# A change to a kernel

A Trainium2 kernel in raw Bass. Each change is traced through the code before it is run; then its result is given, and at the end why.

## The inputs

From the reference program:

~~~python
D_MODEL = 1024
BATCH = 1
SEQ = 512
DEPTH = 2
HEAD_DIM = 64
N_DIFF_HEADS = 8
DIFF_QK_DIM = 32
N_NA_HEADS = 8
DIFF_QK_W = N_DIFF_HEADS * 2 * DIFF_QK_DIM
DIFF_V_W = N_DIFF_HEADS * HEAD_DIM
NA_W = N_NA_HEADS * HEAD_DIM
MIX_WIDTH = DIFF_V_W + NA_W
IN_PROJ_W = 2 * DIFF_QK_W + DIFF_V_W + 3 * NA_W
GRID_W = 64
NA_WIN_H = 8
NA_WIN_W = 16
T5_BUCKETS = 32
T5_MAX_EXACT = 8
T5_MAX_DIST = 128
Q_BLOCK = 128
PEER_HEADS = 8
PEER_N_KEYS = 128
PEER_N_EXPERTS = PEER_N_KEYS * PEER_N_KEYS
PEER_KEY_DIM = 256
PEER_TOPK = 16
PEER_CHUNK = 128
LN_EPS = 1e-5
NEG_INF = -1e30
kernel_name = "hymba_diff_natten_peer_deepnorm_encoder"
_drawn_inputs = setup_inputs
def setup_inputs(seed: int = 0) -> dict:
    key = jax.random.key(seed)
    ks = jax.random.split(key, 20)
    beta = (8 * DEPTH) ** -0.25
    nrm = jax.random.normal
    x = nrm(ks[0], (BATCH, SEQ, D_MODEL), jnp.float32)
    col_scale = jnp.concatenate([jnp.ones((2 * DIFF_QK_W,), jnp.float32),
                                 jnp.full((DIFF_V_W,), beta, jnp.float32),
                                 jnp.ones((2 * NA_W,), jnp.float32),
                                 jnp.full((NA_W,), beta, jnp.float32)])
    w_in = nrm(ks[1], (DEPTH, D_MODEL, IN_PROJ_W), jnp.float32) * (D_MODEL ** -0.5) * col_scale
    w_out = nrm(ks[2], (DEPTH, MIX_WIDTH, D_MODEL), jnp.float32) * (MIX_WIDTH ** -0.5) * beta
    lam_q1 = nrm(ks[3], (DEPTH, DIFF_QK_DIM), jnp.float32) * 0.1
    lam_k1 = nrm(ks[4], (DEPTH, DIFF_QK_DIM), jnp.float32) * 0.1
    lam_q2 = nrm(ks[5], (DEPTH, DIFF_QK_DIM), jnp.float32) * 0.1
    lam_k2 = nrm(ks[6], (DEPTH, DIFF_QK_DIM), jnp.float32) * 0.1
    diff_norm_g = 1.0 + 0.02 * nrm(ks[7], (DEPTH, HEAD_DIM), jnp.float32)
    t5_bias = 0.1 * nrm(ks[8], (T5_BUCKETS, N_DIFF_HEADS), jnp.float32)
    na_rpb = 0.1 * nrm(ks[9], (DEPTH, N_NA_HEADS, 2 * NA_WIN_H - 1, 2 * NA_WIN_W - 1), jnp.float32)
    ln1_g = 1.0 + 0.02 * nrm(ks[10], (DEPTH, D_MODEL), jnp.float32)
    ln1_b = 0.02 * nrm(ks[11], (DEPTH, D_MODEL), jnp.float32)
    peer_wq = nrm(ks[12], (DEPTH, D_MODEL, PEER_HEADS * PEER_KEY_DIM), jnp.float32) * (D_MODEL ** -0.5)
    peer_keys = nrm(ks[13], (DEPTH, 2, PEER_N_KEYS, PEER_KEY_DIM // 2), jnp.float32) * ((PEER_KEY_DIM // 2) ** -0.5)
    peer_u = nrm(ks[14], (DEPTH, PEER_N_EXPERTS, D_MODEL), jnp.float32) * (D_MODEL ** -0.5)
    peer_v = nrm(ks[15], (DEPTH, PEER_N_EXPERTS, D_MODEL), jnp.float32) * beta
    ln2_g = 1.0 + 0.02 * nrm(ks[16], (DEPTH, D_MODEL), jnp.float32)
    ln2_b = 0.02 * nrm(ks[17], (DEPTH, D_MODEL), jnp.float32)
    return {"x": x, "w_in": w_in, "w_out": w_out, "lam_q1": lam_q1, "lam_k1": lam_k1,
            "lam_q2": lam_q2, "lam_k2": lam_k2, "diff_norm_g": diff_norm_g, "t5_bias": t5_bias,
            "na_rpb": na_rpb, "ln1_g": ln1_g, "ln1_b": ln1_b, "peer_wq": peer_wq,
            "peer_keys": peer_keys, "peer_u": peer_u, "peer_v": peer_v,
            "ln2_g": ln2_g, "ln2_b": ln2_b}
def setup_inputs(seed=0):
    import zlib
    import numpy as np
    out = dict(_drawn_inputs(seed))
    spreads = {}
    factors = {'na_rpb': 3.254}
    for name, (base, spread) in spreads.items():
        noise = np.random.default_rng([zlib.crc32(name.encode()), seed]).standard_normal(out[name].shape)
        drawn = base * np.exp(spread * noise) if base else spread * noise
        out[name] = __import__('jax').numpy.asarray(drawn.astype(out[name].dtype))
    for name, factor in factors.items():
        out[name] = (out[name] * factor).astype(out[name].dtype)
    return out
~~~

## The kernel

This version passes the check below. Parts that the changes do not touch are left out, as marked.

~~~python
import math
from contextlib import ExitStack
import concourse.bass as bass
from concourse import mybir
F32 = mybir.dt.float32
F32R = mybir.dt.float32r
U32 = mybir.dt.uint32
ALU = mybir.AluOpType
ACT = mybir.ActivationFunctionType
AX_X = mybir.AxisListType.X
P = 128
D = 1024
T = 512
DEPTH = 2
DC = D // P
TT = T // P
HD = 64
QK = 32
NDH = 8
NNH = 8
NH = NDH + NNH
GW = 64
GR = T // GW
WIN_H, WIN_W = 8, 16
BUCKETS, MAX_EXACT, MAX_DIST = 32, 8, 128
# ... lines 26 to 28 left out
PH = 8
NK = 128
TOPK = 16
# ... lines 32 to 39 left out
TC = GW // TT
TBW = T + (TT - 1) * TC
CB = 8
TB = TC // CB
# ... lines 44 to 46 left out
DRS = 2 * WIN_H - 1
RPW = GW
KC = TC + WIN_W
NKEYS = KC * GR
FIRST_COL = (0, TC - WIN_W // 2, 2 * TC - WIN_W // 2, GW - KC)
EDGE = (0, 1, 1, 2)
SPAN = KC + TC
RPL = TC
RPC = NNH * DRS * RPW + GR * RPW
UNITS = TT * NH
MAPS = 2 * NDH
PARTS = 2 * DIFF_TILES
EG = 2
NG = NK // EG
GT = 4
GU = 8
NR = 16
TD = T - P
# ... lines 65 to 77 left out
    half = BUCKETS // 2
# ... lines 79 to 96 left out
def column_tokens(t, n, g):
    return at(t, (n * TC + g * CB) * D, [[GW * D, GR], [D, CB], [1, D]])
def block_rows(g):
    return slice(g * (P // TB), (g + 1) * (P // TB))
def at(t, offset, ap):
    return bass.AP(t.tensor, offset, ap)
# ... lines 103 to 120 left out
        self.landed = [sem(f"g_landed{i}") for i in range(RING)]
# ... lines 122 to 132 left out
    row = tail.ring[j % RING][:, :]
# ... lines 134 to 140 left out
class Mem:
    def __init__(self, nc, ctx):
        self.nc, self.ctx = nc, ctx
    def sb(self, name, shape, dt=F32):
        return self.ctx.enter_context(self.nc.sbuf_tensor(name, shape, dt))
    def bank(self, name):
        return self.ctx.enter_context(self.nc.psum_tensor(name, [P, 512], F32))
# ... lines 148 to 154 left out
class Chain:
    def __init__(self, sem, eng):
        self.sem, self.eng, self.n = sem, eng, 0
    def done(self, ins):
# ... lines 159 to 168 left out
def transpose_x(nc, x, ident, bank, xt_done):
    for n in range(2 * TT):
        tt = n // 2
# ... lines 172 to 175 left out
def x_high(nc, act, bank, xh, xt_done, xh_done, parts):
    for n in parts:
        _, cs, ts = x_part(n)
        act.wait_ge(xt_done, n + 1)
        nc.scalar.copy(xh[:, cs, ts], bank[n][:, :].rearrange("p (c t) -> p c t", c=4)).then_inc(xh_done, 1)
def x_low(nc, dve, bank, xh, xl, xh_done, xl_done, parts):
    for n in parts:
        _, cs, ts = x_part(n)
# ... lines 184 to 198 left out
def setup(nc, a, per):
    with ExitStack() as ctx:
# ... lines 201 to 204 left out
        bank = [m.bank(f"t5_bank{i}") for i in range(2)]
        s = lambda name: ctx.enter_context(nc.semaphore(name))
        zeroed, made, tabled, x_in, widened, product = (
            s("s_zeroed"), s("s_made"), s("s_tabled"), s("s_x_in"), s("s_widened"), s("s_product"))
        block = ctx.enter_context(nc.Block("setup"))
        @block.sync
        def _(sp):
# ... lines 212 to 221 stand in the diff
            nc.gpsimd.memset(per["mhalf"][:, :], -0.5).then_inc(made, 1)
            nc.gpsimd.iota(per["iota"][:, :], [[1, NK]], base=0, channel_multiplier=0,
                           allow_small_or_imprecise_dtypes=True).then_inc(made, 1)
            pool.wait_ge(zeroed, 1)
            nc.gpsimd.affine_select(out=per["ident"][:, :], in_=per["ident"][:, :], compare_op=ALU.not_equal,
                                    fill=1.0, base=0, pattern=[[-1, P]], channel_multiplier=1).then_inc(made, 1)
        @block.tensor
        def _(pe):
            pe.wait_ge(widened, 1)
            for i in range(2):
                nc.tensor.matmul(bank[i][:, :], wide[:, :, :].rearrange("b h n -> b (h n)"),
                                 onehot[:, i * 512:(i + 1) * 512], start=True, stop=True).then_inc(product, 1)
        @block.vector
        def _(dve):
            dve.wait_ge(tabled, 32)
            nc.vector.tensor_copy(wide[:, :, :], table[:, :, None].to_broadcast([BUCKETS, NDH, REPS]))\
                .then_inc(widened, 1)
            for i in range(2):
                dve.wait_ge(product, i + 1)
                nc.vector.tensor_copy(per["t5_vec"][:, i * 512:(i + 1) * 512], bank[i][:, :])
            dve.wait_ge(made, 3)
            nc.vector.tensor_reduce(per["halves"][:, :], per["ident"][:, :].rearrange("p (n c) -> p n c", n=2),
                                    AX_X, ALU.add)
def mixed_order(lead):
    diff, near = list(range(NDH)), list(range(NDH, NH))
# ... lines 247 to 252 left out
def project(nc, l, a, per, diff, qkv, tb, lam, sem, t5_scratch, rpb_scratch, parts_scratch):
# ... lines 254 to 258 left out
    BANKS = 8
    IN_W = IN_BLOCKS * BW
    HB = BW // 2
    HALVES = 2 * IN_BLOCKS
    with ExitStack() as ctx:
# ... lines 264 to 268 left out
        bank = [m.bank(f"p_bank{b}") for b in range(BANKS)]
# ... lines 270 to 277 left out
        block = ctx.enter_context(nc.Block("project"))
        @block.sync
        def _(sp):
            def load(j):
                src = at(a["w_in"], l * (D * IN_W) + j * HB, [[IN_W, P], [P * IN_W, DC], [1, HB]])
                if j >= 2:
                    sp.wait_ge(lo_done, j - 1)
                sp.dma_start(raw[j % 2][:, :, :], src).then_inc(loaded[j % 2], 16)
            load(0)
            load(1)
            for i, n in enumerate(("lam_q1", "lam_k1", "lam_q2", "lam_k2")):
                sp.dma_start(lqk[:, i, :], at(a[n], l * QK, [[0, P], [1, QK]])).then_inc(par_in, 16)
            sp.dma_start(lcon[:, :], at(a["c_lam"], l * 2, [[0, P], [1, 2]])).then_inc(par_in, 16)
# ... lines 291 to 405 left out
        def _(pe):
# ... lines 407 to 433 left out
def attend(nc, l, a, per, diff, qkv, tb, lam, sem, rpb_scratch, parts_scratch):
    x, ident = per["x"], per["ident"]
    qd, kd = diff
    _, _, dv, nqT, nkT, nv = qkv
    _, _, gd, ls = lam
    neglam = ls[:, 5:6]
    with ExitStack() as ctx:
# ... lines 441 to 443 left out
        wo = m.sb("w_out_half", [P, DC, D // 2])
        nb_raw = wo[:, :, :].rearrange("p c f -> p (c f)")[:, 0:NNH * GR * SPAN]\
            .rearrange("p (h r c) -> p h r c", h=NNH, r=GR)
        wo_end = tb[:, 0:DC * (D // 2)].rearrange("p (c f) -> p c f", c=DC)
        lnp = m.sb("ln1_params", [P, 2, D])
        qn = m.sb("q_na_rows", [P, 4, 2, P])
        PB = 3
        s = [m.sb(f"probs{i}", [P, 2, T]) for i in range(PB)]
        mx = [m.sb(f"rowmax{i}", [P, 2]) for i in range(PB)]
        wT = [m.sb(f"probsT{i}", [P, TT, P]) for i in range(2)]
# ... lines 454 to 456 left out
        cat = m.sb("heads_out", [P, NH, HD])
        ms = m.sb("heads_ms", [P, 2, NDH])
        catT = m.sb("heads_outT", [P, DC, P])
        sq = catT[:, 0:DC // 2, :].rearrange("p c (h d) -> p (c h) d", d=HD)
# ... lines 461 to 476 stand in the diff
        squared, centred, spread = sem("a_squared"), sem("a_centred"), sem("a_spread")
        cat_done, cat_turned, cat_moved, hid, x_done = (
            sem("a_cat"), sem("a_cat_turned"), sem("a_cat_moved"), sem("a_hid"), sem("a_x"))
        o_read = [sem(f"a_o_read{i}") for i in range(2)]
        own = sem("a_dve")
        block = ctx.enter_context(nc.Block("attend"))
# ... lines 483 to 494 stand in the diff
            return head(u) < NDH
# ... lines 496 to 503 stand in the diff
            return (qt + i) % 2
        def with_tails(unit, tail, slots):
            for u in range(UNITS + 2 * NH):
                if u < UNITS + BEHIND:
                    unit(u)
                for qt in range(TT):
                    for piece, slot in slots.items():
                        if qt * NH + slot == u:
                            tail(qt, piece)
        @block.sync
        def _(sp):
            def load_q(qt, g):
# ... lines 516 to 524 stand in the diff
                    if head(u) % 2 == 1 and u + NH < UNITS:
                        sp.wait_ge(scored, before + n)
# ... lines 527 to 537 stand in the diff
                src = at(rpb_scratch, h * DRS * RPW + (GR - 1) * RPW + RPL - 1, [[RPC, P], [RPW, GR], [1, SPAN]])
# ... lines 539 to 548 stand in the diff
            def place(qt, g):
                nc.gpsimd.tensor_tensor(qn[:, g, :, :], nqT[:, g, None, qt * P:(qt + 1) * P].to_broadcast([P, 2, P]),
                                        per["halves"][:, :, None].to_broadcast([P, 2, P]), ALU.mult)\
                    .then_inc(placed, 1)
# ... lines 553 to 559 stand in the diff
                    pool.wait_ge(rms_asked, qt + 1)
                    nc.gpsimd.tensor_tensor(ms[:, 1, :], ms[:, 0, :], per["mhalf"][:, 0:NDH],
                                            ALU.pow).then_inc(rms_done, 1)
                if piece == "spread":
# ... lines 564 to 568 left out
            def masked(edge, hs, n):
                first = (2 - edge) * (WIN_W // 2)
                by_block = lambda t: t.rearrange("p r (g c) -> p g r c", c=CB)
# ... lines 572 to 576 left out
            for h in range(NNH):
                pool.wait_ge(nb_in[h], 16)
                masked(0, slice(h, h + 1), 1).then_inc(nb_ready, 1)
            for edge in (1, 2):
                for h in range(0, NNH, 2):
                    ins = masked(edge, slice(h, h + 2), 2)
                ins.then_inc(nb_ready, 1)
            with_tails(unit, tail, POOL_SLOTS)
        @block.scalar
        def _(act):
# ... lines 587 to 604 stand in the diff
                if u >= BEHIND:
                    move(u - BEHIND)
            def tail(qt, piece):
                if piece == "square":
                    act.wait_ge(o_read[0], qt + 1)
                    if qt >= 1:
                        act.wait_ge(spread, qt)
                    nc.scalar.activation(sq, cat[:, 0:NDH, :], ACT.Square).then_inc(squared, 1)
                if piece in ("turn_na", "turn_diff"):
                    i = 0 if piece == "turn_diff" else 1
                    act.wait_ge(cat_turned, 2 * qt + (2 - i))
                    dst = catT[:, 4 * i:4 * i + 4, :].rearrange("p a b -> p (a b)")
# ... lines 617 to 620 left out
                    else:
                        if qt >= 1:
                            act.wait_ge(spread, qt)
                        nc.scalar.copy(dst, tail_bank(qt, 0)[:, :]).then_inc(cat_moved, 1)
                if piece == "spread":
                    act.wait_ge(centred, qt + 1)
                    nc.scalar.activation(catT[:, :, :].rearrange("p a b -> p (a b)"), x[:, qt, :], ACT.Square,
                                         bias=mv[:, 0:1], accum_out=mv[:, 1:2]).then_inc(spread, 1)
            with_tails(unit, tail, ACT_SLOTS)
        @block.vector
        def _(dve):
            chain = Chain(own, dve)
            def maxima(u):
# ... lines 634 to 642 stand in the diff
                        by_block = lambda t: t
                    else:
                        dve.wait_ge(nb_ready, h - NDH + 1 if qt == 0 else NNH + EDGE[qt])
# ... lines 646 to 654 stand in the diff
                dve.wait_ge(expd, u + 1)
                zz, h = z[u // NH % 2], head(u)
                chain.done(nc.vector.reciprocal(cf[:, 0:1], zz[:, 1, h:h + 1]))
                chain.wait()
                chain.done(nc.vector.scalar_tensor_tensor(cf[:, 1:2], cf[:, 0:1], neglam, zz[:, 0, h:h + 1],
                                                          ALU.mult, ALU.mult))
                chain.wait()
                nc.vector.scalar_tensor_tensor(s[u % PB][:, 0, :], s[u % PB][:, 1, :], cf[:, 1:2],
                                               s[u % PB][:, 0, :], ALU.mult, ALU.add).then_inc(mixed, 1)
# ... lines 664 to 668 left out
            def tail(qt, piece):
                d = cat[:, 0:NDH, :]
                xt = x[:, qt, :]
                if piece in ("read_diff", "read_na"):
# ... lines 673 to 679 left out
                    ins = nc.vector.tensor_tensor(cat[:, hs, :], O[i][:, :].rearrange("p (h d) -> p h d", h=NDH),
# ... lines 681 to 688 left out
                if piece == "gain":
                    dve.wait_ge(rms_done, qt + 1)
                    nc.vector.tensor_tensor(d, d, ms[:, 1, :, None].to_broadcast([P, NDH, HD]),
                                            ALU.mult).then_inc(cat_done, 1)
# ... lines 693 to 699 stand in the diff
                if piece == "add_1":
                    dve.wait_ge(x_done, 2 * (qt + 1))
                    nc.vector.tensor_scalar(mv[:, 0:1], st[:, 0:1], st[:, 1:2], -1.0 / D, ALU.add,
                                            ALU.mult).then_inc(centred, 1)
                if piece == "spread":
                    dve.wait_ge(spread, qt + 1)
                    nc.vector.tensor_scalar(rs[:, 0:1], mv[:, 1:2], 1.0 / D, EPS, ALU.mult,
                                            ALU.add).then_inc(pow_asked, 1)
                if piece == "norm":
                    dve.wait_ge(ln_in, 32)
# ... lines 710 to 716 left out
        def _(pe):
            def scores(u):
                qt, h = u // NH, head(u)
                n, before = maps(u)
                if h % 2 == 0:
                    if is_diff(u):
                        pe.wait_ge(qd_in[h // 2], 64 * (qt + 1))
# ... lines 724 to 754 stand in the diff
                v, first = (dv, 0) if is_diff(u) else ((nv, nv2, nv2, nv)[qt], (0, 0, 1, 2)[qt])
                if v is nv2:
                    pe.wait_ge(nv2_in, 32)
                n = chunks(u)
# ... lines 759 to 762 left out
            def unit(u):
# ... lines 764 to 770 left out
                if u < UNITS:
                    turn(u)
            def tail(qt, piece):
                if piece in ("turn_na", "turn_diff"):
                    i = 0 if piece == "turn_diff" else 1
# ... lines 776 to 782 stand in the diff
                        pe.wait_ge(o_read[1], qt + 1)
                        if qt >= 1:
                            pe.wait_ge(x_done, 2 * qt)
                    for k in range(4):
                        f = 4 * i + k
# ... lines 788 to 808 stand in the diff
    WQ_W = PH * 2 * P
    SETS = 2 * TT
    BLOCKS = GB
# ... lines 812 to 816 left out
    with ExitStack() as ctx:
        m = Mem(nc, ctx)
        raw, wh, wl = stream.raw, stream.hi, stream.lo
        hid = [m.sb(f"r_hid{s}", [P, EG, TD]) for s in range(2)]
        base = m.sb("layer_base", [P, 1])
        place = m.sb("g_place", [P, 2, HK])
        keys = m.sb("keysT", [P, 2, NK])
# ... lines 824 to 828 left out
        rank = m.sb("place_rank", [P, TOPK])
# ... lines 830 to 840 left out
        bank = [m.bank(f"r_bank{i}") for i in range(8)]
# ... lines 842 to 846 left out
        turned, moved, base_in = sem("r_turned"), sem("r_moved"), sem("r_base")
        ranked, placed, offset, looked = sem("r_ranked"), sem("r_placed"), sem("r_offset"), sem("r_looked")
        block = ctx.enter_context(nc.Block("route"))
        @block.sync
        def _(sp):
            def load(n):
                if n < PH:
                    src = at(a["peer_wq"], l * (D * WQ_W) + n * 2 * P, [[WQ_W, P], [P * WQ_W, DC], [1, 2 * P]])
                else:
                    src = u_group(a, l, n - PH)
                if n >= 2:
                    sp.wait_ge(lo_done, n - 1)
                sp.dma_start(raw[n % 2][:, :, :], src).then_inc(loaded[n % 2], 16)
            def store(g):
                sp.wait_ge(t_moved, 2 * (PH + g + 1))
                sp.dma_start(hidden_group(hidden_scratch, g), hid[g % 2][:, :, :]).then_inc(hid_out[g % 2], 16)
# ... lines 863 to 866 left out
            sp.dma_start(base[:, :], at(a["c_base"], l, [[0, P], [1, 1]])).then_inc(base_in, 16)
# ... lines 868 to 875 left out
        def _(act):
            def split(n):
# ... lines 878 to 880 left out
                nc.scalar.copy(wh[n % 2][:, :, :], raw[n % 2][:, :, :]).then_inc(hi_done, 1)
# ... lines 882 to 892 left out
            def move_s(n):
                act.wait_ge(s_done, n + 1)
                dst = sc[n // 2][:, :, :].rearrange("p (t f) k -> p t f k", f=2)[:, :, n % 2, :]
# ... lines 896 to 1012 left out
        def _(pool):
            def split(n):
                pool.wait_ge(hi_done, n + 1)
                pool.wait_ge(lo_done, n)
                nc.gpsimd.tensor_tensor(wl[n % 2][:, :, :], raw[n % 2][:, :, :],
                                        wh[n % 2][:, :, :].bitcast(F32), ALU.subtract).then_inc(lo_done, 1)
            n = FIRST_SPLITS
            for j in range(PH):
                for _ in range(SPLITS[j]):
                    split(n)
                    n += 1
                idxf = vf[j % 2][:, :, :].rearrange("p (b f) k -> p b f k", f=2)
                for f in range(2):
                    pool.wait_ge(placed, j + 1)
                    if j >= 1:
                        pool.wait_ge(looked, 2 * (j - 1) + f + 1)
                    nc.gpsimd.tensor_tensor(hit[f][:, :, :, :],
                                            idxf[:, :, f, None, :].to_broadcast([P, TT, TOPK, TOPK]),
                                            abf[j % 2][:, f, :, :, None].to_broadcast([P, TT, TOPK, TOPK]),
                                            ALU.subtract).then_inc(offset, 1)
            assert n == BLOCKS + 1
# ... lines 1034 to 1067 left out
def gates(nc, l, a, per, xh, xl, picks, stream, tail, stored, hid_out, gate_scratch, hidden_scratch, sem):
# ... lines 1069 to 1072 left out
    TPS = 2
# ... lines 1074 to 1080 left out
        hid = [m.sb(f"g_hid{s}", [P, EG, TD]) for s in range(2)]
        stage.append(m.sb("gate_stage1", [P, NK, ST]))
        u_raw, u_hi, u_lo = stream.raw, stream.hi, stream.lo
        bank = [m.bank(f"g_bank{i}") for i in range(4)]
# ... lines 1085 to 1088 left out
        block = ctx.enter_context(nc.Block("gates"))
# ... lines 1090 to 1094 left out
        def _(sp):
            def load(i, k):
                u_at = sp.snap(l * (NG * UW) + (i * (TPI * UW) + (NR + k) * UW))
                sp.wait_ge(u_ready, i * TPI + (GB + k - 1))
                sp.dma_start(u_raw[k % 2][:, :, :], at(a["uT"], u_at, [[DC * EG * P, P], [EG * P, DC], [1, EG * P]]))\
                    .then_inc(u_in[k % 2], 16)
            def body(i, first):
                for k in range(TPI):
                    load(i, k + 2)
                    h_at = sp.snap(i * (TPI * P * EG * TD) + (NR + k) * (P * EG * TD))
                    sp.wait_ge(act_done, i * (EG * TPI) + EG * (k + 1))
                    sp.dma_start(at(hidden_scratch, h_at, [[EG * TD, P], [1, EG * TD]]),
                                 hid[k % 2][:, :, :].rearrange("p e t -> p (e t)")).then_inc(hid_out[k % 2], 16)
                    if k % TPS == TPS - 1:
                        g_at = sp.snap(i * (2 * P * NK * ST) + k // TPS * (P * NK * ST))
                        sp.wait_ge(g_moved, i * (TPI * GU) + GU * (k + 1))
                        sp.dma_start(at(gate_scratch, g_at, [[NK * ST, P], [1, NK * ST]]),
                                     stage[k // TPS][:, :, :].rearrange("p b t -> p (b t)"))\
                            .then_inc(stored[k // TPS], 16)
            iterations(sp, body)
            sp.wait_ge(stored[0], 16 * ITERS)
        @block.vector
        def _(dve):
            def split_u(i, k):
                dve.wait_ge(u_split, i * TPI + (GB + k + 1))
                nc.vector.tensor_tensor(u_lo[k % 2][:, :, :], u_raw[k % 2][:, :, :], u_hi[k % 2][:, :, :].bitcast(F32),
                                        ALU.subtract).then_inc(u_ready, 1)
            def onehots(i, k, u, free):
                if free:
                    dve.wait_ge(g_done, i * (TPI * GU) + (k * GU + u - 1))
                for t in range(GT):
                    col = i * (TPI * GU * GT) + ((k * GU + u) * GT + t)
                    nc.vector.tensor_scalar(A[u % 2][:, t, :], iota[:, :], key1[:, bass.ds(col, 1)],
                                            gate[:, bass.ds(col, 1)], ALU.is_equal, ALU.mult)
                col = i * (TPI * GU * GT) + (k * GU + u) * GT
                nc.vector.tensor_tensor(B[u % 2][:, :, :], iota[:, None, :].to_broadcast([P, GT, NK]),
                                        key2[:, bass.ds(col, GT)][:, :, None].to_broadcast([P, GT, NK]),
                                        ALU.is_equal).then_inc(ab_done, 1)
            def body(i, first):
                for k in range(TPI):
                    for u in range(GU):
                        onehots(i, k, u, not first or k * GU + u >= 2)
                        if u == GU // 2:
                            split_u(i, k + 1)
            iterations(dve, body)
        @block.gpsimd
        def _(pool):
            for n in range(RING):
                gather(nc, pool, a, tail, n)
        @block.tensor
        def _(pe):
            def body(i, first):
                for k in range(TPI):
                    for u in range(GU):
                        pe.wait_ge(ab_done, i * (TPI * GU) + (k * GU + u + 1))
                        if not first or k * GU + u >= 4:
                            pe.wait_ge(g_moved, i * (TPI * GU) + (k * GU + u - 3))
                        for t in range(GT):
                            ins = nc.tensor.matmul(bank[u % 4][:, t * NK:(t + 1) * NK], A[u % 2][:, t, :],
                                                   B[u % 2][:, t, :], start=True, stop=True)
                        ins.then_inc(g_done, 1)
                        if u == 0:
                            pe.wait_ge(u_ready, i * TPI + (GB + k + 1))
                        e = u * CHUNKS // DC
                        if u * CHUNKS % DC == 0 and not (first and k == 0):
                            pe.wait_ge(act_done, i * (EG * TPI) + (EG * k + e - 1))
                        es = slice(e * P, (e + 1) * P)
                        for c in range(u * CHUNKS % DC, u * CHUNKS % DC + CHUNKS):
                            ins = three_pass(nc, hb[e][:, 0:TD], u_hi[k % 2][:, c, es], u_lo[k % 2][:, c, es],
                                             xh[:, c, 0:TD], xl[:, c, 0:TD], c == 0, c == DC - 1)
                        if c == DC - 1:
                            ins.then_inc(hid_done, 1)
            iterations(pe, body)
# ... lines 1168 to 1192 left out
def experts(nc, l, a, per, xh, xl, stream, tail, stored, hid_out, gate_scratch, hidden_scratch, sem):
    x = per["x"]
    ST = TD // STAGES
    with ExitStack() as ctx:
# ... lines 1197 to 1205 left out
        lnp = m.sb("ln2_params", [P, 2, D])
# ... lines 1207 to 1217 left out
        ln_in = sem("e_ln_in")
# ... lines 1219 to 1224 left out
        block = ctx.enter_context(nc.Block("experts"))
# ... lines 1226 to 1433 left out
        def _(pool):
            for n in range(RING, 2 * HK):
                gather(nc, pool, a, tail, n)
            for n, tt in enumerate(ORDER):
                pool.wait_ge(pow_asked, n + 1)
                nc.gpsimd.tensor_tensor(rs[tt][:, 1:2], rs[tt][:, 0:1], per["mhalf"][:, 0:1],
                                        ALU.pow).then_inc(pow_done, 1)
        @block.tensor
        def _(pe):
# ... lines 1443 to 1482 left out
def build(nc, a, out):
    t5_scratch = nc.dram_tensor("t5_vectors", [P, T5_PITCH], F32).ap()
    rpb_scratch = nc.dram_tensor("rpb_rows", [P, RPC], F32).ap()
# ... lines 1486 to 1488 left out
    with ExitStack() as ctx:
        m = Mem(nc, ctx)
        sem = Sems(nc, ctx)
        per = {
# ... lines 1493 to 1500 left out
        written = ctx.enter_context(nc.semaphore("written"))
        setup(nc, a, per)
        with nc.Fori(0, DEPTH) as l:
            with ExitStack() as mix:
# ... lines 1505 to 1510 left out
                project(nc, l, a, per, diff, qkv, tb, lam, sem, t5_scratch, rpb_scratch, parts_scratch)
                attend(nc, l, a, per, diff, qkv, tb, lam, sem, rpb_scratch, parts_scratch)
            with ExitStack() as ffn:
# ... lines 1514 to 1519 left out
                route(nc, l, a, per, xh, xl, picks, stream, tail, hidden_scratch, sem)
                gates(nc, l, a, per, xh, xl, picks, stream, tail, stored, hid_out, gate_scratch, hidden_scratch, sem)
                experts(nc, l, a, per, xh, xl, stream, tail, stored, hid_out, gate_scratch, hidden_scratch, sem)
            gathered = [x.num for x in tail.landed]
            nc.gpsimd.dma_reset(range(min(gathered), max(gathered) + 1))
            nc.gpsimd.sem_clear(range(min(sem.nums), max(sem.nums) + 1))
            nc.all_engine_barrier(sem_only=True)
        block = ctx.enter_context(nc.Block("store"))
# ... lines 1528 to 1536 stand in the diff
    import numpy as np
    import concourse.bacc as bacc
    from concourse.bass_utils import run_bass_kernel_spmd
    arrays = {n: np.ascontiguousarray(inputs[n]) for n in _NAMES}
    u = np.asarray(inputs["peer_u"]).reshape(DEPTH, NK, NG, EG, DC, P)
# ... lines 1542 to 1547 left out
    maps, aps = {}, {}
    for n, v in arrays.items():
        maps[f"in_{n}"] = v
        aps[n] = nc.dram_tensor(f"in_{n}", v.shape, mybir.dt.from_np(v.dtype), kind="ExternalInput").ap()
# ... lines 1552 to 1555 left out
~~~

## The check

Each version is built for the chip and then run in the instruction-level simulator with its race detector on. The run must end, and the outputs must be finite and agree with the reference within bounds. A version can fail by a data race, a semaphore race, a deadlock, NaN or inf, wrong values, a read of memory that it has not written, or a refusal by the build. The simulator fills memory that was never written with NaN and refuses most reads of bytes that still belong to an earlier tile.

## Change 1, to the kernel above

~~~diff
--- before.py
+++ after.py
@@ -212,10 +212,13 @@
             sp.dma_start(table[:, :], a["t5_bias"]).then_inc(tabled, 16)
             sp.dma_start(onehot[:, :], a["c_t5"]).then_inc(tabled, 16)
             for tt in range(TT):
-                for g in range(TB):
-                    sp.dma_start(per["x"][block_rows(g), tt, :], column_tokens(a["x"], tt, g)).then_inc(x_in, 16)
+                sp.dma_start(per["x"][block_rows(0), tt, :], column_tokens(a["x"], tt, 0)).then_inc(x_in, 16)
             sp.dma_start(per["mask"][:, :, :], a["c_mask"]).then_inc(x_in, 16)
             sp.wait_ge(x_in, 16 * (TT * TB + 1))
+        @block.scalar
+        def _(act):
+            for tt in range(TT):
+                nc.scalar.dma_start(per["x"][block_rows(1), tt, :], column_tokens(a["x"], tt, 1)).then_inc(x_in, 16)
         @block.gpsimd
         def _(pool):
             nc.gpsimd.memset(per["ident"][:, :], 0.0).then_inc(zeroed, 1)
@@ -461,16 +464,20 @@
         st = m.sb("ln_sums", [P, 2])
         mv = m.sb("ln_mv", [P, 2])
         rs = m.sb("ln_rs", [P, 2])
-        SB = 4
+        SB = 3
         S = [m.bank(f"S{i}") for i in range(SB)]
-        Tb, Hb = m.bank("Tb"), m.bank("Hb")
+        Tb, Hb, near = m.bank("Tb"), m.bank("Hb"), m.bank("near")
+        Sn, Tn = near[:, 0:NKEYS], near[:, NKEYS:2 * NKEYS]
         O = [m.bank(f"O{i}") for i in range(2)]
         wo_end_in = sem("a_wo_end")
-        wo_in, ln_in, placed = sem("a_wo"), sem("a_ln_in"), sem("a_placed")
+        ln_in, placed = sem("a_ln_in"), sem("a_placed")
+        wo_in = [sem(f"a_wo{n}") for n in range(4)]
         qd_in = [sem(f"a_qd_in{g}") for g in range(NDH // 2)]
         nv2_in = sem("a_nv2_in")
         nb_in, nb_ready = [sem(f"a_nb{h}") for h in range(NNH)], sem("a_nb_ready")
         scored, maxed, expd, mixed = sem("a_scored"), sem("a_maxed"), sem("a_expd"), sem("a_mixed")
+        scored_na, maxed_na, turned_na, moved_na = (sem("a_scored_na"), sem("a_maxed_na"), sem("a_turned_na"),
+                                                    sem("a_moved_na"))
         turned, moved, summed = sem("a_turned"), sem("a_moved"), sem("a_summed")
         rms_asked, rms_done = sem("a_rms_asked"), sem("a_rms_done")
         pow_asked, pow_done = sem("a_pow_asked"), sem("a_pow_done")
@@ -483,12 +490,15 @@
         ORDERS = [mixed_order(6 if qt == 0 else 2) for qt in range(TT)]
         LAST_DIFF = [max(i for i, h in enumerate(o) if h < NDH) for o in ORDERS]
         AHEAD, BEHIND = 3, 2
-        PE_SLOTS = {"turn_na": 20, "turn_diff": 23, "mul_0": 25, "mul_1": 26, "mul_2": 29, "mul_3": 30}
-        ACT_SLOTS = {"square": 18, "turn_na": 21, "turn_diff": 25, "spread": 33}
-        DVE_SLOTS = {"read_diff": 18, "read_na": 19, "sums": 20, "gain": 22, "add_0": 28, "add_1": 32, "spread": 35,
+        PIECES = 4
+        WO_AT = 8
+        MULS = {f"mul_{n}": u for n, u in enumerate((24, 25, 26, 27, 29, 30, 31, 32))}
+        PE_SLOTS = {"turn_na": 20, "turn_diff": 23, **MULS}
+        ACT_SLOTS = {"square": 18, "turn_na": 21, "turn_diff": 24, "spread": 33}
+        DVE_SLOTS = {"read_diff": 18, "read_na": 19, "sums": 20, "gain": 22, "add_0": 28, "add_1": 33, "spread": 35,
                      "norm": 37}
         POOL_SLOTS = {"sums": 20, "spread": 35}
-        SP_SLOTS = {"mul_1": 26}
+        SP_SLOTS = {f"mul_{n}": MULS[f"mul_{n}"] for n in range(PIECES)}
         def head(u):
             return ORDERS[u // NH][u % NH]
         def is_diff(u):
@@ -496,8 +506,11 @@
         def chunks(u):
             return TT if is_diff(u) else NKEYS // P
         def maps(u):
-            before = u // NH * (2 * NDH + NNH)
-            return 2 if is_diff(u) else 1, before + sum(2 if h < NDH else 1 for h in ORDERS[u // NH][:u % NH])
+            return (2, 2 * rank(u)) if is_diff(u) else (1, rank(u))
+        def rank(u):
+            before = u // NH * NDH
+            same = lambda h: (h < NDH) == is_diff(u)
+            return before + sum(same(h) for h in ORDERS[u // NH][:u % NH])
         def tail_bank(qt, use):
             return (Hb, S[0], S[1], S[2])[use] if qt == TT - 1 else Hb
         def half(qt, i):
@@ -516,9 +529,9 @@
                 for b in range(4):
                     sp.dma_start(qd[b * QK:(b + 1) * QK, 4 * g:4 * g + 4, :].bitcast(F32),
                                  parts(parts_scratch, b // 2, 0, 4 * g, 4, qt * P, P)).then_inc(qd_in[g], 16)
-            def load_wo(dst, i, landed=wo_in):
-                sp.dma_start(dst, at(a["w_out"], l * (D * D) + i * (D // 2), [[D, P], [P * D, DC], [1, D // 2]]))\
-                    .then_inc(landed, 16)
+            def load_wo(dst, i, landed, first, count):
+                src = at(a["w_out"], l * (D * D) + i * (D // 2) + first * (P * D), [[D, P], [P * D, count], [1, D // 2]])
+                sp.dma_start(dst[:, first:first + count, :], src).then_inc(landed, 16)
             def unit(u):
                 if u < UNITS and is_diff(u):
                     n, before = maps(u)
@@ -527,11 +540,18 @@
                         load_q(u // NH + 1, head(u) // 2)
                     if u == (TT - 1) * NH + LAST_DIFF[TT - 1]:
                         sp.wait_ge(maxed, before + n)
-                        load_wo(wo_end, half(TT - 1, 1), wo_end_in)
+                        load_wo(wo_end, half(TT - 1, 1), wo_end_in, 0, DC)
+                if u == WO_AT:
+                    sp.wait_ge(nb_ready, NNH + 2)
+                    for n in range(PIECES):
+                        load_wo(wo, half(0, 0), wo_in[n], 2 * n, 2)
+                    sp.dma_start(lnp[:, 0, :], at(a["ln1_g"], l * D, [[0, P], [1, D]])).then_inc(ln_in, 16)
+                    sp.dma_start(lnp[:, 1, :], at(a["ln1_b"], l * D, [[0, P], [1, D]])).then_inc(ln_in, 16)
             def tail(qt, piece):
-                if piece == "mul_1" and qt + 1 < TT:
-                    sp.wait_ge(hid, 2 * qt + 1)
-                    load_wo(wo[:, :, :], half(qt, 1))
+                n = int(piece[-1])
+                if qt + 1 < TT:
+                    sp.wait_ge(hid, 2 * PIECES * qt + n + 1)
+                    load_wo(wo, half(qt, 1), wo_in[n], 2 * n, 2)
             for g in range(NDH // 2):
                 load_q(0, g)
             for h in range(NNH):
@@ -539,10 +559,6 @@
                 sp.dma_start(nb_raw[:, h, :, :], src).then_inc(nb_in[h], 16)
             sp.dma_start(nv2[0:P // 2, :, :], nv[P // 2:P, 0:TT - 1, :]).then_inc(nv2_in, 16)
             sp.dma_start(nv2[P // 2:P, :, :], nv[0:P // 2, 1:TT, :]).then_inc(nv2_in, 16)
-            sp.wait_ge(nb_ready, NNH + 2)
-            load_wo(wo[:, :, :], half(0, 0))
-            sp.dma_start(lnp[:, 0, :], at(a["ln1_g"], l * D, [[0, P], [1, D]])).then_inc(ln_in, 16)
-            sp.dma_start(lnp[:, 1, :], at(a["ln1_b"], l * D, [[0, P], [1, D]])).then_inc(ln_in, 16)
             with_tails(unit, tail, SP_SLOTS)
         @block.gpsimd
         def _(pool):
@@ -553,7 +569,7 @@
             def unit(u):
                 if u + NH < UNITS and not is_diff(u) and head(u) % 2 == 1:
                     n, before = maps(u)
-                    pool.wait_ge(scored, before + n)
+                    pool.wait_ge(scored_na, before + n)
                     place(u // NH + 1, (head(u) - NDH) // 2)
             def tail(qt, piece):
                 if piece == "sums":
@@ -587,18 +603,19 @@
             def exps(u):
                 n, before = maps(u)
                 for k in range(n):
-                    act.wait_ge(maxed, before + k + 1)
+                    act.wait_ge(maxed if is_diff(u) else maxed_na, before + k + 1)
                     keys = T if is_diff(u) else NKEYS
                     ins = nc.scalar.activation(s[u % PB][:, k, 0:keys], s[u % PB][:, k, 0:keys], ACT.Exp, scale=-1.0,
                                                bias=mx[u % PB][:, k:k + 1],
                                                accum_out=z[u // NH % 2][:, k, head(u):head(u) + 1])
                 ins.then_inc(expd, 1)
             def move(u):
-                act.wait_ge(turned, u + 1)
+                d, n = is_diff(u), chunks(u)
+                act.wait_ge(turned if d else turned_na, rank(u) + 1)
                 if u >= 2:
                     act.wait_ge(summed, u - 1)
-                n = chunks(u)
-                nc.scalar.copy(wT[u % 2][:, 0:n, :].rearrange("p a b -> p (a b)"), Tb[:, 0:n * P]).then_inc(moved, 1)
+                nc.scalar.copy(wT[u % 2][:, 0:n, :].rearrange("p a b -> p (a b)"),
+                               (Tb[:, :] if d else Tn)).then_inc(moved if d else moved_na, 1)
             def unit(u):
                 if u < UNITS:
                     exps(u)
@@ -634,9 +651,10 @@
                 qt, h = u // NH, head(u)
                 n, before = maps(u)
                 if u >= PB:
-                    dve.wait_ge(turned, u - PB + 1)
+                    dve.wait_ge(turned if is_diff(u - PB) else turned_na, rank(u - PB) + 1)
                 for k in range(n):
-                    dve.wait_ge(scored, before + k + 1)
+                    dve.wait_ge(scored if is_diff(u) else scored_na, before + k + 1)
+                    src = S[(before + k) % SB][:, :] if is_diff(u) else Sn
                     if is_diff(u):
                         keys, first = T, h * T5_W + (TT - 1 - qt) * P
                         bias = tb[:, first:first + T]
@@ -646,9 +664,10 @@
                         keys, bias = NKEYS, nb[:, EDGE[qt], :, h - NDH, :, :].rearrange("p g r c -> p g (r c)")
                         by_block = lambda t: t.rearrange("p (g k) -> p g k", k=GR * CB)
                     nc.vector.tensor_tensor_reduce(by_block(s[u % PB][:, k, 0:keys]),
-                                                   by_block(S[(before + k) % SB][:, 0:keys]), bias, -1.0,
+                                                   by_block(src), bias, -1.0,
                                                    -GONE, ALU.add, ALU.min,
-                                                   mx[u % PB][:, k:k + 1]).then_inc(maxed, 1)
+                                                   mx[u % PB][:, k:k + 1])\
+                        .then_inc(maxed if is_diff(u) else maxed_na, 1)
             def mix(u):
                 if not is_diff(u):
                     return
@@ -693,7 +712,7 @@
                 if piece in ("add_0", "add_1"):
                     i = int(piece == "add_1")
                     f = half(qt, i)
-                    dve.wait_ge(hid, 2 * qt + i + 1)
+                    dve.wait_ge(hid, PIECES * (2 * qt + i + 1))
                     xs = x[:, qt, f * 512:(f + 1) * 512]
                     nc.vector.scalar_tensor_tensor(xs, xs, ALPHA, tail_bank(qt, 2 + i)[:, :], ALU.mult,
                                                    ALU.add, accum_out=st[:, i:i + 1]).then_inc(x_done, 1)
@@ -724,31 +743,33 @@
                     else:
                         pe.wait_ge(placed, qt * (NNH // 2) + (h - NDH) // 2 + 1)
                 for k in range(n):
-                    if before + k >= SB:
-                        pe.wait_ge(maxed, before + k - SB + 1)
-                    out = S[(before + k) % SB][:, :]
                     if is_diff(u):
+                        if before + k >= SB:
+                            pe.wait_ge(maxed, before + k - SB + 1)
+                        out = S[(before + k) % SB][:, :]
                         q, key = qd[:, 2 * h + k, :], kd[:, 2 * h + k, :]
                     else:
-                        first = FIRST_COL[qt] * GR
+                        if before >= 1:
+                            pe.wait_ge(maxed_na, before)
+                        first, out = FIRST_COL[qt] * GR, Sn
                         q, key = qn[:, (h - NDH) // 2, h % 2, :], nkT[:, (h - NDH) // 2, first:first + NKEYS]
-                        out = out[:, 0:NKEYS]
                     ins = nc.tensor.matmul(out, q, key, start=True, stop=True)
-                    ins.then_inc(scored, 1)
+                    ins.then_inc(scored if is_diff(u) else scored_na, 1)
             def turn(u):
                 if is_diff(u):
                     pe.wait_ge(mixed, NDH * (u // NH) + head(u) + 1)
                 else:
                     pe.wait_ge(expd, u + 1)
-                if u >= 1:
-                    pe.wait_ge(moved, u)
+                dst, done, read = (Tb, turned, moved) if is_diff(u) else (Tn, turned_na, moved_na)
+                if rank(u) >= 1:
+                    pe.wait_ge(read, rank(u))
                 for k in range(chunks(u)):
-                    ins = nc.tensor.transpose(Tb[:, k * P:(k + 1) * P], s[u % PB][:, 0, k * P:(k + 1) * P],
+                    ins = nc.tensor.transpose(dst[:, k * P:(k + 1) * P], s[u % PB][:, 0, k * P:(k + 1) * P],
                                               ident[:, :])
-                ins.then_inc(turned, 1)
+                ins.then_inc(done, 1)
             def values(u):
                 h = head(u)
-                pe.wait_ge(moved, u + 1)
+                pe.wait_ge(moved if is_diff(u) else moved_na, rank(u) + 1)
                 if h % NDH == 0 and u >= NH:
                     pe.wait_ge(o_read[h // NDH], u // NH)
                 qt = u // NH
@@ -776,7 +797,7 @@
                     if i == 0:
                         pe.wait_ge(cat_done, qt + 1)
                         if qt == TT - 1:
-                            pe.wait_ge(maxed, maps(UNITS - 1)[1] + 1)
+                            pe.wait_ge(maxed, 2 * NDH * TT)
                         else:
                             pe.wait_ge(cat_moved, 2 * qt + 1)
                     else:
@@ -788,21 +809,22 @@
                         src = cat[:, 2 * f:2 * f + 2, :].rearrange("p h d -> p (h d)")
                         ins = nc.tensor.transpose(tail_bank(qt, 1 - i)[:, k * P:(k + 1) * P], src, ident[:, :])
                     ins.then_inc(cat_turned, 1)
-                if piece in ("mul_0", "mul_1", "mul_2", "mul_3"):
-                    i, part = divmod(int(piece[-1]), 2)
-                    if (qt, i) == (TT - 1, 1):
+                if piece in MULS:
+                    i, part = divmod(int(piece[-1]), PIECES)
+                    end = (qt, i) == (TT - 1, 1)
+                    w = wo_end if end else wo
+                    if end:
                         pe.wait_ge(wo_end_in, 16)
                     else:
-                        pe.wait_ge(wo_in, 16 * (qt + i + 1))
+                        pe.wait_ge(wo_in[part], 16 * (qt + i + 1))
                     if i == 0:
                         pe.wait_ge(cat_moved, 2 * qt + 2)
                     elif qt < TT - 1:
                         pe.wait_ge(x_done, 2 * qt + 1)
-                    for c in range(4 * part, 4 * part + 4):
-                        ins = nc.tensor.matmul(tail_bank(qt, 2 + i)[:, :], catT[:, c, :], (wo_end if (qt, i) == (TT - 1, 1) else wo)[:, c, :],
+                    for c in (2 * part, 2 * part + 1):
+                        ins = nc.tensor.matmul(tail_bank(qt, 2 + i)[:, :], catT[:, c, :], w[:, c, :],
                                                start=(c == 0), stop=(c == DC - 1))
-                    if part == 1:
-                        ins.then_inc(hid, 1)
+                    ins.then_inc(hid, 1)
             with_tails(unit, tail, PE_SLOTS)
 def route(nc, l, a, per, xh, xl, picks, stream, tail, hidden_scratch, sem):
     x, ident, iota = per["x"], per["ident"], per["iota"]
@@ -1528,9 +1550,13 @@
         @block.sync
         def _(sp):
             for tt in range(TT):
-                for g in range(TB):
-                    sp.dma_start(column_tokens(out, tt, g), per["x"][block_rows(g), tt, :]).then_inc(written, 16)
+                sp.dma_start(column_tokens(out, tt, 0), per["x"][block_rows(0), tt, :]).then_inc(written, 16)
             sp.wait_ge(written, 16 * TT * TB)
+        @block.scalar
+        def _(act):
+            for tt in range(TT):
+                nc.scalar.dma_start(column_tokens(out, tt, 1), per["x"][block_rows(1), tt, :]).then_inc(written, 16)
+            act.wait_ge(written, 16 * TT * TB)
 _NAMES = ["x", "w_in", "w_out", "lam_q1", "lam_k1", "lam_q2", "lam_k2", "diff_norm_g", "t5_bias", "ln1_g", "ln1_b",
           "peer_wq", "peer_u", "peer_v", "ln2_g", "ln2_b"]
 def kernel(**inputs):
~~~

### Trace

1. Hunks in order.
- `setup`, sync/scalar: the four `x` loads of `block_rows(1)` move to the ACT queue; `x_in` is shared.
- `attend` names: `SB` goes 4 to 3; a new bank `near` is split into `Sn` and `Tn`; `wo_in` becomes four semaphores; new `scored_na`, `maxed_na`, `turned_na`, `moved_na`.
- Slots: eight `mul_n` pieces; ACT `turn_diff` 25 to 24; DVE `add_1` 32 to 33; SP slots for `mul_0..3`.
- `maps`/`rank`: counts are kept separately for diff and near units.
- SP: `load_wo` in pieces, first loads at `u == WO_AT`; `tail` per piece.
- Pool: waits `scored_na`.
- ACT: `exps` and `move` choose the semaphore and `Tb` or `Tn`.
- DVE: `maxima` reads `S` or `Sn`; `add_i` waits `hid` in fours.
- PE: `scores`, `turn`, `values` split by kind; last-tile wait becomes `2 * NDH * TT`; mul pieces each increment `hid`.
- `store`: half of the output DMAs move to ACT, with both engines waiting on `written`.

2. x loads and stores. TC = 64/4 = 16 and CB = 8, so TB = 2. SP issues 4 loads plus the mask and ACT issues 4: 9 DMAs, 144. SP waits `16 * (TT * TB + 1)` = 144, the full total, so sharing one semaphore leaves no ambiguous count. Stores: 8 DMAs, 128, and both waits ask for 128. Closed.

3. Banks. S0..S2, Tb, Hb, near, O0, O1 make 8, each a full 2 KiB. NKEYS = KC*GR = (16+16)*8 = 256, so `Sn` is columns 0..255 and `Tn` 256..511 of one bank. `chunks(u)` for near is 2, so the transposes fill exactly 256 columns. No access out of bounds. `Tb[:, :]` for diff is 4*128 = 512, as before. `tail_bank` uses only S[0..2], which still exist.

4. Does `start=True` in `Sn` harm `Tn`? The Trainium skill's PSUM page says it clears the bank's written bits and leaves the data. Both uses of `near` are single-shot, so no partial sum is lost.

5. Counts. Near rank runs 0..31, with 8 per tile. Diff `maps` gives 2*rank; the final diff total is 64 = `2 * NDH * TT`. `scores` of near rank r waits `maxed_na >= r`, meaning the previous `Sn` has been read. `turn` of near rank r waits `moved_na >= r`, meaning the previous `Tn` has been moved. `values` waits rank+1. First trip r = 0: no wait on either. Last r = 31: waits 31, available. The diff waits have the same form with three banks: rank 2, maps 4 and 5, wait `maxed` 2 and 3. Data in each half is protected by itself.

6. Output weights. Piece n of `wo` is loaded once at u = 8, then once per qt = 0..2 after `hid >= 8*qt + n + 1`. That count is the completion of `mul_n` of that tile, the last reader of those two chunks. `mul` waits `wo_in[part] >= 16*(qt+i+1)`: qt=0 i=0 needs 16, qt=0 i=1 needs 32, qt=1 i=0 needs 32, qt=3 i=0 needs 64, and there are four loads per piece. One DMA is in flight per semaphore. `nb_raw` overlaps `wo`, and the first load waits `nb_ready >= NNH + 2`. Closed.

7. Deadlock by slots? DVE `add_0` at 28 wants `hid` 4 from PE slot 27; `add_1` at 33 wants 8 from PE slot 32. PE slot 32 needs `mixed` up to unit 32 at most; where DVE's `unit` does `mix` is left out, but the base already ran with DVE mixing near its own slot. PE `mul_0` at 24 wants `cat_moved` from ACT slot 24, which wants `cat_turned` from PE slot 23. PE `mul_4` at 29 wants `x_done` from DVE slot 28. No cycle shows in the printed lines. The last tile ends by slot 48+37 = 85, below 96.

8. Can PE write `Tn` while DVE reads `Sn` of the same bank? Take two near units u and v = u+2 with ranks r and r+1. Sixteen slots hold eight near heads after a lead of 2 or 6, so neighbours at most two apart exist, whatever the left-out `mixed_order` does exactly.
- PE writer: `turn(u)` waits `expd >= u+1` and `moved_na >= r`, then transposes into `near` columns 256..511.
- DVE reader: `maxima(v)` waits turn of unit v-3 = u-1, `scored_na >= r+2` and `nb_ready`, then reads `near` columns 0..255 on all 128 partitions.

9. Does any chain join them? `turn(u)` after `maxima(v)`: `expd` for u comes from `exps(u)`, which waits `maxed_na >= r+1`, that is `maxima(u)`, not `maxima(v)`. The preceding turn(u-1), if diff, waits `mixed` of u-1, and mix(u-1) must itself precede `maxima(v)`, because that waits for turn(u-1). So no.
`maxima(v)` after `turn(u)`: the turn wait stops at u-1. `scores(v)` would have to be issued after `turn(u)`; the PE `unit` body is partly left out, but `turn(u)` is its last printed statement and `AHEAD` is 3, so `scores(u+2)` precedes it. Nothing joins the pair.

10. Timing of the pair. `turn(u-1)` completing releases `maxima(v)` on DVE, and `turn(u)` is the next turn on PE with its `expd` typically already met. The two start close together, so the overlap is plausible in ordinary running, not only in a contrived schedule.

11. The rule. The Trainium skill's PSUM page states that two engines in one bank and quadrant collide even at disjoint columns, and advises guarding by bank. Before the change `Tb` and each `S` were whole banks, so a transpose never shared a bank with a score read.

12. Other pairs on `near`: `move(u)` on ACT reads `Tn` while PE may write `Sn` for a later near unit, since `scores` waits only `maxed_na` and not `moved_na`. ACT's read of `Tn` beside DVE's read of `Sn` has no direct wait either; how far the left-out order of `values` closes these cannot be said. Step 9 does not depend on it.

13. Weighing. The weights, counters, slots and DMA splits close on printed lines. The one fault is the bank shared by `Sn` and `Tn`, guarded only per half. It is met in the first tile with near units. Data values would stay right if the conflict were not reported, which is the remaining way to pass. Forecast: an unordered PSUM bank access between the PE transpose into `Tn` and the DVE read of `Sn`.

Verdict before the run: it fails with a data race (chance of passing: 33 in 100).

### Result

The version failed with a data race.

~~~text
PsumBankConflict: PSUM bank conflict (core 0): DVE READ(near) and the earlier PE WRITE(near) both use PSUM bank 5, partitions 0-31, and nothing orders them: the earlier instruction is PE instruction #866 and engine DVE is only synchronized with PE instructions through #858.
Prior Instruction I-2637 :  PE Matmult out=[dt.float32@near_set+384:[[512, 128], [1, 128]]] in=[dt.float32@ident_set:[[128, 128], [1, 128]], dt.float32@probs0_set+128:[[1024, 128], [1, 128]]] start_tensor_calc=True stop_tensor_calc=True is_transpose=True tile_size=(128, 128) tile_position=(0, 0)  update:S[a_turned_na]++1
Current Instruction I-2014 : DVE TENSOR_TENSOR_REDUCE_ADD_MIN wait:S[a_nb_ready]>=2 out=[dt.float32@probs2_set:[[1024, 128], [1, 256]], dt.float32@rowmax2_set:[[2, 128], [1, 1]]] in=[dt.float32@near_set:[[512, 128], [1, 256]], dt.float32@na_bias_set+64:[[6144, 128], [512, 4], [1, 64]], 300000000000000000000000000000000000000, -1] isa_opcode=175 verify=True op_name=TENSOR_TENSOR_REDUCE_ADD_MIN rd1_en=True subdim=0 shape=CustomDveShape.STT imm2=0.0 row=2 perf_max=0 stateful=False 
~~~

## Trying a fix

Steps 8 and 9 found it: PE #866 is the near `turn` writing `near_set+384`, in `Tn`; I-2014 is the `maxima` reading `Sn`, with `nb_ready` 2, head 9. DVE knew PE only through #858. A repair that keeps `Sn` and `Tn` in one bank must order PE, DVE and ACT bank-wide, including step 12's pairs.

~~~diff
--- before.py
+++ after.py
@@ -512,4 +512,6 @@
             same = lambda h: (h < NDH) == is_diff(u)
             return before + sum(same(h) for h in ORDERS[u // NH][:u % NH])
+        def nears(end):
+            return sum(not is_diff(v) for v in range(end))
         def tail_bank(qt, use):
             return (Hb, S[0], S[1], S[2])[use] if qt == TT - 1 else Hb
@@ -652,5 +654,5 @@
                 n, before = maps(u)
                 if u >= PB:
-                    dve.wait_ge(turned if is_diff(u - PB) else turned_na, rank(u - PB) + 1)
+                    dve.wait_ge(turned if is_diff(u - PB) else moved_na, rank(u - PB) + 1)
                 for k in range(n):
                     dve.wait_ge(scored if is_diff(u) else scored_na, before + k + 1)
@@ -752,4 +754,6 @@
                         if before >= 1:
                             pe.wait_ge(maxed_na, before)
+                        if nears(u - AHEAD) >= 1:
+                            pe.wait_ge(moved_na, nears(u - AHEAD))
                         first, out = FIRST_COL[qt] * GR, Sn
                         q, key = qn[:, (h - NDH) // 2, h % 2, :], nkT[:, (h - NDH) // 2, first:first + NKEYS]
@@ -761,4 +765,5 @@
                 else:
                     pe.wait_ge(expd, u + 1)
+                    pe.wait_ge(maxed_na, nears(min(u + PB, UNITS)))
                 dst, done, read = (Tb, turned, moved) if is_diff(u) else (Tn, turned_na, moved_na)
                 if rank(u) >= 1:
~~~

Near `turn(u)` follows every near `maxima` through u+2; `maxima(u+3)` follows `move(u)`; near `scores` follows moves through four units back. Later pairs follow PE order, so all three engines are ordered on `near`. The risk is deadlock: if units 27 and 29 were both near, `turn(27)` would wait behind `add_0`, which needs `mul_3`. Likely alternating heads after the lead make unit 27 diff. A hidden second fault remains possible. Chance of passing: 80 in 100.

The patched version passed the check.

The pass bears out the missing bank-wide order; the patched version was not run on a chip. It cures the fault and keeps the split, giving up overlap on `near`. The `moved_na` wait also holds diff `maxima`, which read `S`: more order than needed there. The two waits for the ACT pairs were not tested alone. The counts from `AHEAD` and `PB` rest on left-out order in PE's `unit`, the deadlock estimate on `mixed_order` and on DVE's left-out `unit`.

## Why change 1 failed

The deciding rule is the Trainium skill's PSUM page: two engines conflict by bank and quadrant, even at disjoint columns. Before the change, `Tb` and each `S` bank had its own waits, and they covered the whole bank.

A chip is harmed too where the two overlap: the page reports `PSUM_COLLISION` and mostly wrong data for colliding readers.

The trace in hindsight. Steps 8 to 11 decided it.

Step 11 is false in "a transpose never shared a bank with a score read": in the last tile `tail_bank(qt, 1 - i)` with i = 0 is `S[0]`, a score bank, guarded there by the wait on `maxed`.

Step 13's "Data values would stay right" does not hold on a chip, for the reason just given.

Step 8's spacing guessed at `mixed_order`, and step 9's issue order of `scores` rested on the partly left-out PE `unit`; the message settles that the pair is unordered. The ACT pairs of step 12 stay unsettled for the failing version: the message reports only the PE and DVE pair, and the patched version adds waits for all of them together.

To carry over. When a change packs two buffers into one PSUM bank on the same quadrants, look for an order between every access to one buffer and every access to the other by a different engine, since waits that protect each buffer alone do not prevent a bank conflict.
